# A change to a kernel

A Trainium2 kernel in raw Bass. Each change is traced through the code before it is run; then its result is given, and at the end why.

## The inputs

From the reference program:

~~~python
D_MODEL = 1024
BATCH = 1
SEQ = 1024
DEPTH = 1
CHUNK = 64
Q_BLOCK = 128
PLE_DIM = 256
D_FF = 4 * D_MODEL
EPS = 1e-6
GLA_HEADS = 4
GLA_DK = D_MODEL // 16
GLA_DV = D_MODEL // 8
GLA_GATE_RANK = 16
GLA_TAU = 16.0
GLA_WIDTH = GLA_HEADS * GLA_DV
MLA_HEADS = 8
MLA_NOPE = 64
MLA_ROPE = 32
MLA_V = 64
MLA_QK = MLA_NOPE + MLA_ROPE
MLA_Q_RANK = 256
MLA_KV_RANK = 128
MLA_WIDTH = MLA_HEADS * MLA_V
ROPE_THETA = 10000.0
D_MIX = GLA_WIDTH + MLA_WIDTH
IN_SPLITS = (GLA_HEADS * GLA_DK, GLA_HEADS * GLA_DK, GLA_WIDTH, GLA_GATE_RANK,
             GLA_WIDTH, MLA_Q_RANK, MLA_KV_RANK, MLA_ROPE)
D_IN = (GLA_HEADS * GLA_DK * 2 + GLA_WIDTH * 2 + GLA_GATE_RANK
        + MLA_Q_RANK + MLA_KV_RANK + MLA_ROPE)
CTX_LEN = 256
GRID_W = 64
N_MIXERS = 3
N_ATTN = (DEPTH + 2) // N_MIXERS
N_FNET = (DEPTH + 1) // N_MIXERS
N_RWKV = DEPTH // N_MIXERS
NORM_EPS = 1e-6
DA_HEADS = 8
DA_HEAD_DIM = D_MODEL // DA_HEADS // 2
ROPE_BASE = 10000.0
SUBLN_EPS = 1e-5
FN_GROUPS = 8
def setup_inputs(seed=0):
    out = dict(first_inputs(seed))
    for name, value in second_inputs(seed + 1).items():
        if name != "x":
            out[name + "_2"] = value
    return out
def setup_inputs(seed=0):
    import zlib
    import numpy as np
    out = dict(_drawn_inputs(seed))
    spreads = {}
    factors = {'gla_gate_b': 3.049,
     'mla_q_norm': 7.237,
     'mla_kv_norm': 3.843,
     'qk_norm_q': 6.832,
     'qk_norm_k': 6.745,
     'ple_norm': 4.795,
     'b_ple_gate': 4.874,
     'ctx_2': 8.0,
     'c_ctx_2': 7.507,
     'norm_gain_2': 8.0,
     'ada_b_2': 8.0,
     'final_gain_2': 7.722,
     'da_lam_q_2': 8.0,
     'da_lam_k_2': 8.0,
     'da_subln_gain_2': 22.15}
    for name, (base, spread) in spreads.items():
        noise = np.random.default_rng([zlib.crc32(name.encode()), seed]).standard_normal(out[name].shape)
        drawn = base * np.exp(spread * noise) if base else spread * noise
        out[name] = jnp.asarray(drawn.astype(out[name].dtype))
    for name, factor in factors.items():
        out[name] = (out[name] * factor).astype(out[name].dtype)
    return out
~~~

## The kernel

This version passes the check below. Parts that the changes do not touch are left out, as marked.

~~~python
from contextlib import ExitStack
import concourse.bass as bass
from concourse import mybir
F32 = mybir.dt.float32
F32R = mybir.dt.float32r
I32 = mybir.dt.int32
ALU = mybir.AluOpType
ACT = mybir.ActivationFunctionType
AX = mybir.AxisListType
P = 128
S = 1024
D = 1024
TT = S // P
KT = D // P
NCOL = 512
HALVES = S // NCOL
# ... lines 17 to 25 left out
SLOTS = 4
# ... lines 27 to 128 left out
class Weights:
    def __init__(self, chip, name, ctx, groups, done=None):
# ... lines 131 to 135 left out
        self.loaded = [c.sem(f"{name}_w_loaded{i}", ctx) for i in range(SLOTS)]
# ... lines 137 to 141 left out
        self.first = [sum(len(x) for x in groups[:g]) for g in range(len(groups) + 1)]
# ... lines 143 to 145 left out
    def load_chunk(self, sp, n):
# ... lines 147 to 150 left out
        for piece in (ap if isinstance(ap, list) else [ap]):
            w = piece.shape[1]
            sp.dma_start(self.stage[:, n % SLOTS, at:at + w], piece).then_inc(self.loaded[n % SLOTS], 16)
# ... lines 154 to 160 left out
    def split_hi(self, act, n):
        g, k, _ = self.chunks[n]
        act.wait_ge(self.loaded[n % SLOTS], 16 * self._loads(n))
# ... lines 164 to 193 left out
class GlaFirst:
# ... lines 195 to 198 left out
    def __init__(self, chip, ctx):
        c = chip
        self.c, self.nc = c, c.nc
        sb = lambda n, s, dt=F32: c.sb("gf_" + n, s, dt, ctx=ctx, side="right")
        sem = lambda n: c.sem("gf_" + n, ctx)
        UT, NQ = self.UT, self.NQ
        self.qk = sb("qk", [P, 2, 2, UT])
        self.diff = sb("diff", [P, 2, UT])
        self.glowT = sb("glowT", [GR, S])
        self.w2, self.gb = sb("w2", [GR, 2 * P]), sb("gb", [P, 2])
        self.reset, self.low, self.mag, self.b, self.expn = (sb(x, [P, UT]) for x in ("reset", "low", "mag", "b", "expn"))
        self.dec = sb("dec", [P, 2, 4])
        self.cond_in, self.cond = sb("cond_in", [P, KT, 2]), sb("cond", [P, KT, 32])
        with ExitStack() as up:
            up_sb = lambda n, s: c.sb("pp_" + n, s, F32R, ctx=up, side="right")
            self.cT = up_sb("cT_hi", [P, 2, 3, P]), up_sb("cT_lo", [P, 2, 3, P])
            self.wq = up_sb("wq_hi", [P, 2, 768]), up_sb("wq_lo", [P, 2, 768])
            self.wk = up_sb("wk_hi", [P, 1024]), up_sb("wk_lo", [P, 1024])
        self.qs, self.ks = sb("qs", [P, NQ + 1, UT]), sb("ks", [P, NQ + 1, UT])
        self.expo = sb("expo", [P, 2, UT])
        sb("expo_rest", [P, UT])
        self.q, self.k = self.qk[:, 0], self.qk[:, 1]
        (self.loaded, self.qk_loaded, self.reset_ready, self.gl_turned, self.gl_ready, self.pre_ready, self.mag_ready,
         self.low_ready, self.ln_ready, self.b_ready, self.diff_ready, self.exp_ready, self.q_used, self.k_used,
         self.act_done, self.dve_done, self.cond_loaded, self.cond_zero, self.cond_ready) = (
            sem(x) for x in ("loaded", "qk_loaded", "reset_ready", "gl_turned", "gl_ready", "pre_ready", "mag_ready",
                             "low_ready", "ln_ready", "b_ready", "diff_ready", "exp_ready", "q_used", "k_used",
                             "act_done", "dve_done", "cond_loaded", "cond_zero", "cond_ready"))
    def difference(self, slot, block_len, ref, sign=1):
        bb = self.b[:].rearrange("p (n t) -> p n t", t=block_len)
        rr = bb[:, :, ref:ref + 1].to_broadcast([P, self.UT // block_len, block_len])
        o = self.diff[:, slot].rearrange("p (n t) -> p n t", t=block_len)
        return self.nc.vector.tensor_tensor(o, bb, rr, ALU.subtract) if sign > 0 else \
            self.nc.vector.tensor_tensor(o, rr, bb, ALU.subtract)
    def turn_low(self, pe, half, bank, zc, ident):
        if half:
            pe.wait_ge(self.gl_ready, half)
        for i in range(4):
            last = self.nc.tensor.transpose(bank[0:GR, i * P:(i + 1) * P], zc[:, 4 * half + i, 0:GR], ident[:])
        last.then_inc(self.gl_turned, 1)
    def gates(self, pe, bank):
        pe.wait_ge(self.gl_ready, 2)
        pe.wait_ge(self.loaded, 32)
        self.nc.tensor.matmul(bank[:], self.w2[:, 0:P], self.glowT[:, 0:self.UT], start=True, stop=True)\
            .then_inc(self.pre_ready, 1)
    def low_out(self, act, half, bank):
        act.wait_ge(self.gl_turned, half + 1)
        self.nc.scalar.activation(self.glowT[:, half * NCOL:(half + 1) * NCOL], bank[0:GR, :], ACT.Copy)\
            .then_inc(self.gl_ready, 1)
    def logarithm(self, act, bank):
        act.wait_ge(self.pre_ready, 1)
        self.nc.scalar.activation(self.mag[:], bank[:], ACT.Abs, bias=self.gb[:, 0:1]).then_inc(self.mag_ready, 1)
        act.wait_ge(self.mag_ready, 1)
        self.nc.scalar.activation(self.mag[:], self.mag[:], ACT.Exp, scale=-1.0).then_inc(self.act_done, 1)
        act.wait_ge(self.act_done, 1)
        self.nc.scalar.activation(self.mag[:], self.mag[:], ACT.Ln, bias=1.0).then_inc(self.ln_ready, 1)
    def level(self, act, i):
        act.wait_ge(self.diff_ready, i + 1)
        if i == 2:
            act.wait_ge(self.q_used, 1)
            act.wait_ge(self.k_used, 1)
        self.nc.scalar.activation(self.diff[:, i % 2], self.diff[:, i % 2], ACT.Abs).then_inc(self.act_done, 1)
        act.wait_ge(self.act_done, 2 + i)
        self.nc.scalar.activation(self.expo[:, i % 2], self.diff[:, i % 2], ACT.Exp, scale=-1.0 / self.TAU)\
            .then_inc(self.exp_ready, 1)
    def both_signs(self, act):
        act.wait_ge(self.diff_ready, 4)
        act.wait_ge(self.q_used, 2)
        act.wait_ge(self.k_used, 2)
        self.nc.scalar.activation(self.expo[:, 1], self.diff[:, 1], ACT.Exp, scale=1.0 / self.TAU)\
            .then_inc(self.exp_ready, 1)
        self.nc.scalar.activation(self.expn[:], self.diff[:, 1], ACT.Exp, scale=-1.0 / self.TAU).then_inc(self.exp_ready, 1)
    def across(self, act):
        act.wait_ge(self.q_used, 3)
        act.wait_ge(self.k_used, 3)
        self.nc.scalar.activation(self.expo[:, 0], self.b[:], ACT.Exp, scale=1.0 / self.TAU).then_inc(self.exp_ready, 1)
        act.wait_ge(self.diff_ready, 5)
        act.wait_ge(self.q_used, 4)
        self.nc.scalar.activation(self.expo[:, 1], self.diff[:, 0], ACT.Exp, scale=1.0 / self.TAU)\
            .then_inc(self.exp_ready, 1)
    def decayed_query(self, dve, i, need, src):
        dve.wait_ge(self.exp_ready, need)
        self.nc.vector.tensor_tensor(self.qs[:, i], self.q[:, 0], src, ALU.mult).then_inc(self.q_used, 1)
# ... lines 282 to 292 stand in the diff
        dve.wait_ge(self.dve_done, 1)
        dve.wait_ge(self.reset_ready, 2)
        nc.vector.tensor_tensor_scan(self.b[:], self.reset[:], self.low[:], 0.0, ALU.mult, ALU.add).then_inc(self.b_ready, 1)
        dve.wait_ge(self.b_ready, 1)
        self.difference(0, 2 * self.LEVELS[0], self.LEVELS[0] - 1).then_inc(self.diff_ready, 1)
        self.difference(1, 2 * self.LEVELS[1], self.LEVELS[1] - 1).then_inc(self.diff_ready, 1)
    def upper_levels(self, dve):
        self.decayed_query(dve, 0, 1, self.expo[:, 0])
        self.difference(0, 2 * self.LEVELS[2], self.LEVELS[2] - 1).then_inc(self.diff_ready, 1)
        self.decayed_query(dve, 1, 2, self.expo[:, 1])
        self.difference(1, 16, 7).then_inc(self.dve_done, 1)
        dve.wait_ge(self.dve_done, 2)
        self.nc.vector.tensor_scalar(self.diff[:, 1], self.diff[:, 1], 80.0 * self.TAU, -80.0 * self.TAU, ALU.min, ALU.max)\
            .then_inc(self.diff_ready, 1)
    def lower_levels(self, dve):
        self.decayed_query(dve, 2, 3, self.expo[:, 0])
        self.difference(0, P, P - 1, -1).then_inc(self.diff_ready, 1)
        self.decayed_query(dve, 3, 4, self.expo[:, 1])
    def last_level(self, dve):
        dve.wait_ge(self.exp_ready, 6)
        self.nc.vector.tensor_copy(self.dec[:, 0], self.expo[:, 0].rearrange("p (c t) -> p c t", t=P)[:, :, P - 1])\
            .then_inc(self.dve_done, 1)
        self.decayed_query(dve, 4, 6, self.expo[:, 0])
def project_and_prepare(nc, chip, a, d, first):
    c = chip
    GW = 256
    ZW = GR + MQR + MKVR + MROPE
    QW = MH * MQK // 2
    KVW = MH * (MNOPE + MV) // 2
    TWO_PI_HI, TWO_PI_MID, TWO_PI_LO = 6.28125, 0.0019350051879882812, 3.0199159819e-07
    w_in = a["w_in"][0]
    g_low = GH * GDK * 2 + GH * GDV
    g_r = g_low + GR
    c_q = g_r + GH * GDV
    first_col = [None, 0, GW, g_r, g_r + GW, NCOL, NCOL + GW]
    GATE = (3, 4)
    FEATURE = (1, 2)
    GROUPS = len(first_col)
    outs = [(g, o) for g in range(GROUPS) for o in range(4 if g in FEATURE else TT)]
    halves_of = lambda g: 2 if g == 0 or g in FEATURE else 1
    slots = [(n, part) for n, (g, o) in enumerate(outs) for part in range(halves_of(g))]
    first_out = [min(n for n, (x, _) in enumerate(outs) if x == g) for g in range(GROUPS)]
    Z = 2 * TT
    START = 5
    PERIOD = 7
# ... lines 338 to 345 stand in the diff
    with ExitStack() as ctx:
        sb = lambda n, s, dt=F32: c.sb("pp_" + n, s, dt, ctx=ctx)
        sem = lambda n: c.sem("pp_" + n, ctx)
        free = c.H[:].rearrange("p a n -> p (a n)")
        zc = free[:, 0:TT * ZW].rearrange("p (t n) -> p t n", t=TT)
        at = TT * ZW
        nrm = free[:, at:at + 4 * MH * MQK].rearrange("p (b q h n) -> p b q h n", b=2, q=2, h=MH)
        w_f = free[:, at:at + 3 * 1024].rearrange("p (m n) -> p m n", m=3)
        at += 3 * 1024
        junk = free[:, at:at + 1280]
        with ExitStack() as early:
            rows = c.sb("pp_rows", [P, 4, D], ctx=early)
            scaled = c.sb("pp_scaled", [P, 2, D], ctx=early)
        qk_hi = sb("qk_hi", [MQK, 2, MH, P], F32R)
        qk_lo = sb("qk_lo", [MQK, 2, MH, P], F32R)
        ring = sb("ring", [P, RING, NCOL])
        gain_row = first.diff[:].rearrange("p a n -> p (a n)")
        x_mean, x_rstd = sb("x_mean", [P, TT]), sb("x_rstd", [P, TT])
        (cT_hi, cT_lo), (wq_hi, wq_lo), (wk_hi, wk_lo) = first.cT, first.wq, first.wk
        zjunk = sb("zjunk", [P, MQR])
        cn = sb("cn", [P, 2, 384])
        ss = sb("ss", [P, TT, 3])
        ssm = sb("ssm", [P, TT, 2])
        rstd = sb("rstd", [P, TT, 2])
        gc = sb("gc", [P, 3])
        gq, gk = sb("gq", [P, MQK]), sb("gk", [P, MQK])
        pos_i = sb("pos_i", [P, TT], I32)
        pos = sb("pos", [P, TT])
        freq = sb("freq", [P, 16])
        with ExitStack() as early:
            ang, t1, t2 = (c.sb(f"pp_{x}", [P, TT, 16], ctx=early) for x in ("ang", "t1", "t2"))
            turn_i = c.sb("pp_turn_i", [P, TT, 16], I32, ctx=early)
        v_lo = sb("v_lo", [P, MH, MV], F32R)
        cos, sin = sb("cos", [P, TT, 16]), sb("sin", [P, TT, 16])
        rop = sb("rop", [P, 2, 4, MH, 16])
        ssh, msh, rsh = sb("ssh", [P, 2, 2, MH]), sb("msh", [P, 2, 2, MH]), sb("rsh", [P, 2, 2, MH])
        v_hi = sb("v_hi", [P, MH, MV], F32R)
        stage = first.qk[:].rearrange("p a b n -> p (a b) n")
        piece_stage = stage.rearrange("p a (b n) -> p (a b) n", b=2)
        w_hi, w_lo = sb("w_hi", [P, KT, 2 * GW], F32R), sb("w_lo", [P, KT, 2 * GW], F32R)
        up_bank = c.banks("pp_up", ctx, 4)
        c_bank, turn_bank = c.banks("pp_turn", ctx, 2)
        p_bank = c.banks("pp_ps", ctx, 2)
        x_loaded = [sem(f"x_loaded{t}") for t in range(TT)]
        gain_loaded = sem("gain_loaded")
        x_squared, x_mean_ready, x_rstd_ready, x_scaled, x_turned, x_hi_ready, x_lo_ready = (
            sem(n) for n in ("x_squared", "x_mean_ready", "x_rstd_ready", "x_scaled", "x_turned", "x_hi_ready", "x_lo_ready"))
        z_loaded = [sem(f"z_loaded{i}") for i in range(SLOTS)]
        w_loaded = [sem(f"w_loaded{i}") for i in range(2 * SLOTS)]
        w_hi_ready, w_lo_ready = sem("w_hi_ready"), sem("w_lo_ready")
        result_ready, copied = sem("result_ready"), sem("copied")
        stored = [sem(f"stored{i}") for i in range(RING)]
        loaded, norm_gains_loaded = sem("loaded"), sem("norm_gains_loaded")
        u_loaded = [sem(f"u_loaded{n}") for n in range(3)]
        u_hi_ready, u_split = sem("u_hi_ready"), sem("u_split")
        dve_step, pool_step = sem("dve_step"), sem("pool_step")
        ss_ready, rstd_ready = sem("ss_ready"), sem("rstd_ready")
        c_scaled, c_turned, c_hi, c_lo = sem("c_scaled"), sem("c_turned"), sem("c_hi"), sem("c_lo")
        table_arg, table_ready = sem("table_arg"), sem("table_ready")
        up_q_ready, up_k_ready, norm_read = sem("up_q_ready"), sem("up_k_ready"), sem("norm_read")
        squares, head_ss, mean_ready, head_rstd, v_hi_ready, v_lo_ready = (
            sem(x) for x in ("squares", "head_ss", "mean_ready", "head_rstd", "v_hi_ready", "v_lo_ready"))
        roped, turned, hi_ready, lo_ready = sem("roped"), sem("turned"), sem("hi_ready"), sem("lo_ready")
        q_out, v_out = sem("q_out"), sem("v_out")
        block = ctx.enter_context(nc.Block())
        u_rows = [a["mla_w_uq"][0, 0:P, :], a["mla_w_uq"][0, P:2 * P, :], a["mla_w_ukv"][0]]
        u_dst = [(wq_hi[:, 0], wq_lo[:, 0]), (wq_hi[:, 1], wq_lo[:, 1]), (wk_hi[:], wk_lo[:])]
        tok_of = lambda t: slice(t * P, (t + 1) * P)
        def head_bank(t, m):
            return up_bank[0] if t == TT - 1 and m % 2 else turn_bank
        def x_bank(t, b):
            return up_bank[2 * (t % 2) + b] if t < 4 else turn_bank
        def turned_at(s):
            if s < 2:
                return [(s + 1, 0), (s + 1, 1)]
            t, b = divmod(s + 4, 2)
            return [(t, b)] if t < TT else []
        def squared_at(s):
            return s + 2 if s < 2 else s // 2 + 3 if s % 2 == 0 and s < 10 else None
        def width(g):
# ... lines 426 to 432 left out
        def result(n):
            g, o = outs[n]
            bank = p_bank[n % 2]
            if g in FEATURE:
                f, h = divmod(o, HALVES)
                return bank[:], ring[:, n % RING, :], d["gqk"][2 * (g - 1) + f, :, h * NCOL:(h + 1) * NCOL]
            name = "gr" if g in GATE else "gv"
            cols = slice((g - 3) % 2 * GW, (g - 3) % 2 * GW + GW)
            return bank[:, 0:GW], ring[:, n % RING, 0:GW], d[name][o][:, cols]
# ... lines 442 to 444 left out
        def _(sp):
# ... lines 446 to 464 left out
            sp.dma_start(gc[:, 0:2], a["mla_q_norm"][0].rearrange("(k p) -> p k", p=P)).then_inc(loaded, 16)
            sp.dma_start(gc[:, 2:3], a["mla_kv_norm"][0].rearrange("(k p) -> p k", p=P)).then_inc(loaded, 16)
            sp.dma_start(gq[:], a["qk_norm_q"].to_broadcast([P, MQK])).then_inc(loaded, 16)
            sp.dma_start(gk[:], a["qk_norm_k"].to_broadcast([P, MQK])).then_inc(loaded, 16)
            sp.dma_start(pos_i[:], a["positions"][0].rearrange("(t p) -> p t", p=P)).then_inc(loaded, 16)
            sp.dma_start(freq[:], a["inv_freq"].to_broadcast([P, 16])).then_inc(loaded, 16)
# ... lines 471 to 480 left out
            sp.dma_start(first.w2[:], a["gla_gate_w2"][0]).then_inc(first.loaded, 16)
            sp.dma_start(first.gb[:], a["gla_gate_b"][0].rearrange("(k p) -> p k", p=P)).then_inc(first.loaded, 16)
# ... lines 483 to 594 left out
        def _(act):
# ... lines 596 to 608 left out
            def take(n):
# ... lines 610 to 620 left out
                bank, held, _ = result(n)
                if n - first_out[1] >= RING:
                    act.wait_ge(stored[n % RING], 16 * stores_at(n - RING))
                nc.scalar.activation(held, bank, ACT.Silu if g in GATE else ACT.Copy,
# ... lines 625 to 627 left out
            def latents_high(t):
                act.wait_ge(loaded, 16 * 6)
                act.wait_ge(c_turned, t + 1)
                for j in range(3):
                    nc.scalar.activation(cT_hi[:, t % 2, j, :], c_bank[:, j * P:(j + 1) * P], ACT.Copy,
# ... lines 633 to 680 left out
            for s in range(STEPS):
# ... lines 682 to 713 left out
                if s in LOW_TURNS:
                    first.low_out(act, LOW_TURNS.index(s), c_bank)
                if s == CONDITION:
# ... lines 717 to 719 left out
                if s == LOGARITHM:
                    act.preload_act_table_set("natural_log_exp_and_others")
                    act.wait_ge(first.loaded, 32)
                    first.logarithm(act, c_bank)
                if s == UPPER:
# ... lines 725 to 727 left out
                if s == LOWER:
                    first.level(act, 2)
                    first.both_signs(act)
                if s == ACROSS:
# ... lines 732 to 738 left out
        def _(dve):
# ... lines 740 to 752 left out
            def latents_low(t):
                dve.wait_ge(c_hi, 3 * t + 3)
                for j in range(3):
                    nc.vector.scalar_tensor_tensor(
                        out=cT_lo[:, t % 2, j, :], in0=c_bank[:, j * P:(j + 1) * P], scalar=gc[:, j:j + 1],
# ... lines 758 to 785 left out
                steps[0] += 1
                dve.wait_ge(squares, 4 * t + 4)
                step(nc.vector.tensor_reduce(out=ssh[:, b, 1], in_=junk[:, 768:1280].rearrange("p (h n) -> p h n", h=MH),
                                             op=ALU.add, axis=AX.X))
                nc.vector.tensor_scalar(ssh[:, b, 1], ssh[:, b, 1], ss[:, t, 2:3], None, ALU.add).then_inc(head_ss, 1)
            def values_low(t):
                dve.wait_ge(v_hi_ready, 2 * t + 2)
                for g in range(2):
                    last = nc.vector.tensor_tensor(
                        v_lo[:, 4 * g:4 * g + 4, :],
                        up_bank[2 + g][:].rearrange("p (h n) -> p h n", h=4)[:, :, MNOPE:],
                        v_hi[:, 4 * g:4 * g + 4, :].bitcast(F32), ALU.subtract)
                last.then_inc(v_lo_ready, 1)
            def normed(t):
                b = t % 2
                dve.wait_ge(head_rstd, t + 1)
                rs = rsh[:, b]
                for g in range(2):
                    hs = slice(4 * g, 4 * g + 4)
                    nc.vector.tensor_tensor(nrm[:, b, 0, hs], up_bank[g][:, 0:QW].rearrange("p (h n) -> p h n", h=4),
                                            rs[:, 0, hs].unsqueeze(2).to_broadcast([P, 4, MQK]), ALU.mult)\
                        .then_inc(norm_read, 1)
                    nc.vector.tensor_tensor(nrm[:, b, 1, hs, 0:MNOPE],
                                            up_bank[2 + g][:].rearrange("p (h n) -> p h n", h=4)[:, :, 0:MNOPE],
                                            rs[:, 1, hs].unsqueeze(2).to_broadcast([P, 4, MNOPE]), ALU.mult)\
                        .then_inc(norm_read, 1)
                step(nc.vector.tensor_tensor(nrm[:, b, 1, :, MNOPE:],
                                             zc[:, t, 400:432].unsqueeze(1).to_broadcast([P, MH, MROPE]),
                                             rs[:, 1].unsqueeze(2).to_broadcast([P, MH, MROPE]), ALU.mult))
            def rope(t, q):
                b = t % 2
                g = (gq, gk)[q]
                x = nrm[:, b, q]
                dve.wait_ge(norm_read, 4 * t + 4)
                step(nc.vector.tensor_tensor(x, x, g[:].unsqueeze(1).to_broadcast([P, MH, MQK]), ALU.mult))
                x1, x2 = x[:, :, 64:80], x[:, :, 80:96]
                cs = cos[:, t].unsqueeze(1).to_broadcast([P, MH, 16])
                sn = sin[:, t].unsqueeze(1).to_broadcast([P, MH, 16])
                for m, (u, v) in enumerate(((x1, cs), (x2, sn), (x2, cs), (x1, sn))):
                    nc.vector.tensor_tensor(rop[:, b, m], u, v, ALU.mult).then_inc(dve_step, 1)
                steps[0] += 4
                dve.wait_ge(dve_step, steps[0])
                nc.vector.tensor_tensor(x1, rop[:, b, 0], rop[:, b, 1], ALU.subtract).then_inc(roped, 1)
                nc.vector.tensor_tensor(x2, rop[:, b, 2], rop[:, b, 3], ALU.add).then_inc(roped, 1)
            def low(t, m):
                q, g = divmod(m, 2)
                dve.wait_ge(hi_ready, 4 * t + m + 1)
                nc.vector.tensor_tensor(qk_lo[:, q, 4 * g:4 * g + 4, :],
                                        head_bank(t, m)[0:MQK].rearrange("p (h n) -> p h n", h=4),
                                        qk_hi[:, q, 4 * g:4 * g + 4, :].bitcast(F32), ALU.subtract).then_inc(lo_ready, 1)
            def scale_x(t):
                dve.wait_ge(x_rstd_ready, t + 1)
                nc.vector.scalar_tensor_tensor(out=scaled[:, t % 2], in0=rows[:, t % 4], scalar=x_rstd[:, t:t + 1],
                                               in1=gain_row, op0=ALU.mult, op1=ALU.mult).then_inc(x_scaled, 1)
            def x_low(t, b):
                dve.wait_ge(x_hi_ready, 2 * t + b + 1)
                nc.vector.tensor_tensor(c.Xlo.halves[b][:, :, tok_of(t)],
                                        x_bank(t, b)[:].rearrange("p (j n) -> p j n", j=4),
                                        c.Xhi.halves[b][:, :, tok_of(t)].bitcast(F32), ALU.subtract).then_inc(x_lo_ready, 1)
            dve.wait_ge(gain_loaded, 16)
            for t in range(4):
                scale_x(t)
                if t:
                    for b in range(2):
                        x_low(t - 1, b)
            dve.wait_ge(loaded, 16 * 6)
            tables()
            scale_x(4)
            for b in range(2):
                x_low(3, b)
            latents_scaled(0)
            x_low(4, 0)
            latents_scaled(1)
            x_low(4, 1)
            scale_x(5)
            latents_low(0)
            x_low(5, 0)
            scale_x(6)
            x_low(5, 1)
            dve.wait_ge(table_ready, 2)
# ... lines 866 to 871 stand in the diff
                if t >= 1:
                    low(t - 1, 0)
                if t < TT:
                    values_low(t)
                if t == 0:
                    x_low(6, 1)
                if t >= 1:
                    low(t - 1, 1)
# ... lines 880 to 886 stand in the diff
                    first.upper_levels(dve)
                if t == 0:
                    x_low(7, 0)
                if t + 1 < TT:
# ... lines 891 to 906 stand in the diff
        def _(pe):
            def project(s):
                n, part = slots[s]
                g, o = outs[n]
                parts = halves_of(g)
                bank = p_bank[n % 2][:, 0:NCOL if g in FEATURE else width(g)]
                if part == 0 and n >= 2:
                    pe.wait_ge(copied, n - 1)
                if g == 0:
                    pe.wait_ge(x_lo_ready, 2 * o + part + 1)
                for k in range(part * KT // parts, (part + 1) * KT // parts):
                    if o == 0:
                        pe.wait_ge(w_lo_ready, g * KT + k + 1)
                    cols = columns(g)
                    if g in FEATURE:
                        f, h = divmod(o, HALVES)
                        ws = slice(cols.start + f * P, cols.start + (f + 1) * P)
                        ah, al = w_hi[:, k, ws], w_lo[:, k, ws]
                        bh, bl = (x[:, k, h * NCOL:(h + 1) * NCOL] for x in (c.Xhi, c.Xlo))
                    else:
                        ah, al = (x[:, k, o * P:(o + 1) * P] for x in (c.Xhi, c.Xlo))
                        bh, bl = w_hi[:, k, cols], w_lo[:, k, cols]
                    nc.tensor.matmul(bank, ah, bh, start=k == 0, stop=False, skip_group_check=True)
                    nc.tensor.matmul(bank, ah, bl, start=False, stop=False, skip_group_check=True)
                    last = nc.tensor.matmul(bank, al, bh, start=False, stop=k == KT - 1, skip_group_check=True)
                if part == parts - 1:
                    last.then_inc(result_ready, 1)
            def turn_latents(t):
                pe.wait_ge(c_scaled, 2 * t + 2)
                if t:
# ... lines 937 to 942 stand in the diff
            def queries_up(t):
                pe.wait_ge(c_lo, 3 * t + 3)
                if t:
                    pe.wait_ge(norm_read, 4 * t)
                else:
                    pe.wait_ge(u_split, 3)
                    pe.wait_ge(x_lo_ready, 2 * 4)
                for g in range(2):
                    last = product(nc, up_bank[g][:, 0:QW],
                                   [((cT_hi[:, t % 2, k], cT_lo[:, t % 2, k]),
                                     (wq_hi[:, k, g * QW:(g + 1) * QW], wq_lo[:, k, g * QW:(g + 1) * QW]))
                                    for k in range(2)], QW)
                last.then_inc(up_q_ready, 1)
            def keys_up(t):
                if t:
                    pe.wait_ge(v_lo_ready, t)
                for g in range(2):
                    last = product(nc, up_bank[2 + g][:],
                                   [((cT_hi[:, t % 2, 2], cT_lo[:, t % 2, 2]),
                                     (wk_hi[:, g * KVW:(g + 1) * KVW], wk_lo[:, g * KVW:(g + 1) * KVW]))], KVW)
                last.then_inc(up_k_ready, 1)
            def turn(t, m):
                q, g = divmod(m, 2)
                pe.wait_ge(roped, 4 * t + 2 * (q + 1))
                read = 4 * t + m - (1 if t == TT - 1 and m else 0)
                pe.wait_ge(*((lo_ready, read) if read else (x_lo_ready, 2 * TT)))
                for h in range(4):
                    last = nc.tensor.transpose(head_bank(t, m)[0:MQK, h * P:(h + 1) * P], nrm[:, t % 2, q, 4 * g + h, :],
                                               c.ident[:])
                last.then_inc(turned, 1)
            def turn_x(t, b):
                pe.wait_ge(x_scaled, t + 1)
                if t in (2, 3):
                    pe.wait_ge(x_lo_ready, 2 * (t - 2) + b + 1)
                elif 2 * t + b > 8:
                    pe.wait_ge(x_lo_ready, 2 * t + b)
                for j in range(4):
                    last = nc.tensor.transpose(x_bank(t, b)[:, tok_of(j)], scaled[:, t % 2, tok_of(4 * b + j)], c.ident[:])
                last.then_inc(x_turned, 1)
            for b in range(2):
                turn_x(0, b)
            for s in range(STEPS):
                if s < len(slots):
                    project(s)
                for t, b in turned_at(s):
                    turn_x(t, b)
                if s >= START:
                    t, r = piece(s)
                    if r == 0 and t < TT:
                        queries_up(t)
                    if r == 1 and t < TT:
                        keys_up(t)
                    if r == 4 and t + 1 < TT:
                        turn_latents(t + 1)
                    if r in (2, 3, 5, 6) and t >= 1:
                        turn(t - 1, (2, 3, 5, 6).index(r))
                if s in LOW_TURNS:
                    if s == LOW_TURNS[0]:
                        pe.wait_ge(c_lo, 3 * (TT - 1))
                    first.turn_low(pe, LOW_TURNS.index(s), c_bank, zc, c.ident)
                if s == GATES:
                    first.gates(pe, c_bank)
def gated_linear_attention(nc, chip, a, d, first):
    c = chip
    CH = 4
    UT = first.UT
    UNITS = [(h, p) for h in range(TT // CH) for p in range(GH // 2)]
    LEVELS, TAU, NQ = first.LEVELS, first.TAU, first.NQ
    CHUNKS = len(UNITS) * CH
    MOD_AT = 2
    BLOCKS = ([(0, 0, P, 0, P)] + [(1, at, 64, 0, 64) for at in range(0, P, 64)] +
              [(NQ - 1, at, 32, 0, 32) for at in range(0, P, 32)] + [(2, at, 16, 16, 16) for at in range(0, P, 32)])
    with ExitStack() as ctx:
        sb = lambda n, s, dt=F32: c.sb("gla_" + n, s, dt, ctx=ctx)
        sem = lambda n: c.sem("gla_" + n, ctx)
        qs, ks = (first.qs, sb("qs", [P, NQ + 1, UT])), (first.ks, sb("ks", [P, NQ + 1, UT]))
        q, k = (first.q, sb("q", [P, 2, UT])), (first.k, sb("k", [P, 2, UT]))
        ada_row = sb("ada_row", [P, 2, NCOL])[0:2]
        expo = first.expo
        with ExitStack() as later:
# ... lines 1023 to 1026 left out
        glowT, w2, gb = first.glowT, first.w2, first.gb
        gain = sb("gain", [P, 1])
        causal = sb("causal", [P, P])
        reset, low, mag, b, diff, expn, dec = (first.reset, first.low, first.mag, first.b, first.diff, first.expn, first.dec)
# ... lines 1031 to 1049 left out
        pre_ready = first.pre_ready
        act_step, dve_step, pool_step = sem("act_step"), sem("dve_step"), sem("pool_step")
        mag_ready, low_ready, ln_ready, b_ready = first.mag_ready, first.low_ready, first.ln_ready, first.b_ready
# ... lines 1053 to 1143 left out
        def _(act):
# ... lines 1145 to 1150 left out
            def prep(u, part):
                h, p = UNITS[u]
                if part == 0:
                    act.wait_ge(pre_ready, u + 1)
                    if u:
                        act.wait_ge(b_ready, u)
                    nc.scalar.activation(mag[:], banks[0][:], ACT.Abs, bias=gb[:, p:p + 1]).then_inc(mag_ready, 1)
                    act.wait_ge(mag_ready, u + 1)
# ... lines 1159 to 1225 left out
        def _(dve):
# ... lines 1227 to 1232 left out
            def prep(u, part):
# ... lines 1234 to 1240 left out
                if part == 0:
                    dve.wait_ge(mag_ready, u + 1)
                    nc.vector.tensor_scalar(low[:], banks[0][:], gb[:, p:p + 1], 0.0, ALU.add, ALU.min)\
                        .then_inc(low_ready, 1)
                    dve.wait_ge(low_ready, u + 1)
                    dve.wait_ge(ln_ready, u + 1)
                    step(nc.vector.tensor_tensor(low[:], low[:], mag[:], ALU.subtract))
                    if u:
                        dve.wait_ge(exp_ready, 7 * u)
                    nc.vector.tensor_tensor_scan(b[:], reset[:], low[:], 0.0, ALU.mult, ALU.add).then_inc(b_ready, 1)
# ... lines 1251 to 1349 left out
        def _(pe):
            def gates(u):
                h, p = UNITS[u]
                if u:
                    pe.wait_ge(low_ready, u)
                if u >= 3:
                    pe.wait_ge(lo_ready, 2 * (u - 2))
                nc.tensor.matmul(banks[0][:], w2[:, p * P:(p + 1) * P], glowT[:, h * UT:(h + 1) * UT],
                                 start=True, stop=True).then_inc(pre_ready, 1)
# ... lines 1359 to 1405 left out
            def out(u, hd):
                pe.wait_ge(o_done, (u + 1) * CH)
                ahead = min(u + 3, len(UNITS))
                pe.wait_ge(mag_ready, ahead)
                pe.wait_ge(low_ready, ahead)
# ... lines 1411 to 1451 left out
def latent_attention(nc, chip, a, d):
# ... lines 1453 to 1457 left out
    G = U // 2
# ... lines 1459 to 1472 left out
    def products(g):
        r = 2 * g % PER
        out = []
        for base, place, keys in ((W, 0, QT - r), (0, QT - r, r + 2)):
            for j in range(keys):
                skip = P if j == keys - 1 else 0
                for low in (False, True):
                    out.append((slice(base + skip, base + W), j, place + j, skip, low, j == 0 and not low))
        return out
    with ExitStack() as ctx:
# ... lines 1483 to 1559 left out
        def _(pe):
# ... lines 1561 to 1598 left out
            def values(n):
# ... lines 1600 to 1610 left out
                for cols, j, place, skip, low, first in (todo[cut:] if half else todo[:cut]):
                    if low:
# ... lines 1613 to 1682 left out
        def _(dve):
# ... lines 1684 to 1691 left out
            def low(u, i):
# ... lines 1693 to 1704 left out
            for n in STEPS:
                if 0 <= n + 2 < U:
                    row_min(n + 2, 1)
                if 0 <= n < U:
                    low(n, 0)
                    low(n, 1)
                if n + 3 < U:
                    row_min(n + 3, 0)
                if 0 <= n < U:
                    low(n, 2)
# ... lines 1715 to 1722 left out
def residual_to_differential(nc, chip, a, d):
    c = chip
    G = D_FF // NCOL
    FT = NCOL // P
    PK = 2
    UP, DOWN = FT * HALVES, TT * HALVES
    UPS, DOWNS, GATES = G * UP, G * DOWN, HALVES * TT
# ... lines 1730 to 1767 left out
    with ExitStack() as ctx:
# ... lines 1769 to 1800 left out
        loaded = [sem(f"loaded{i}") for i in range(SLOTS)]
# ... lines 1802 to 1877 left out
        def _(sp):
            def load(n):
                if n >= SLOTS:
                    sp.wait_ge(w_lo_ready, n - SLOTS + 1)
                sp.dma_start(stage[:, n % SLOTS], rows(n)).then_inc(loaded[n % SLOTS], 16)
# ... lines 1883 to 2018 left out
        def _(act):
            def split(n):
                act.wait_ge(loaded[n % SLOTS], 16 * (n // SLOTS + 1))
# ... lines 2022 to 2162 left out
        def _(dve):
# ... lines 2164 to 2225 left out
            def gated(n):
# ... lines 2227 to 2234 left out
                if n + 2 < GATES:
# ... lines 2236 to 2249 left out
            for n in range(GATES):
# ... lines 2251 to 2276 left out
            def low(n):
# ... lines 2278 to 2285 left out
            for n in range(N):
                if n - 1 in rope_index:
                    low(n - 1)
                if n in rope_index:
                    rotate(n)
                elif has_low[n]:
                    low(n)
        @block.tensor
        def _(pe):
# ... lines 2295 to 2304 left out
            def by_tile(bank, t, slot, signal, first=None):
                product(nc, bank[:], [((c.Xhi[:, k, tok_of(t)], c.Xlo[:, k, tok_of(t)]),
# ... lines 2307 to 2383 left out
            for n in range(GATES):
                project(n)
                if n + 3 < GATES:
# ... lines 2387 to 2390 left out
            def result(n):
# ... lines 2392 to 2400 left out
                elif n in (1, 3, 4):
                    pe.wait_ge(logit_ready, GATES - 2 + (1, 3, 4).index(n))
                elif n in (2, 5):
                    pe.wait_ge(mul_ready, GATES - 1 + (2, 5).index(n))
# ... lines 2405 to 2428 left out
def differential_attention(nc, chip, a, d):
# ... lines 2430 to 2439 left out
    with ExitStack() as ctx:
# ... lines 2441 to 2596 left out
        def _(dve):
# ... lines 2598 to 2616 left out
            def low(n, i):
# ... lines 2618 to 2630 left out
            for n in STEPS:
                if 0 <= n + 2 < N:
                    row_min(n + 2, 1)
                if 0 <= n < N:
                    low(n, 0)
                    low(n, 1)
# ... lines 2637 to 2642 left out
                if 0 <= n < N:
                    low(n, 2)
def head_norm_project(nc, chip, a, d, out):
# ... lines 2646 to 2654 left out
    with ExitStack() as ctx:
# ... lines 2656 to 2851 left out
        def _(dve):
# ... lines 2853 to 2869 left out
            def low(n):
# ... lines 2871 to 2875 left out
            def add(n):
# ... lines 2877 to 2879 left out
                bank = banks[n % QT2][:]
                nc.vector.tensor_tensor(bank, bank, gate[:, cols], ALU.mult).then_inc(gated, 1)
                dve.wait_ge(gated, n + 1)
                nc.vector.tensor_tensor(c.H[:, t, cols], c.H[:, t, cols], bank, ALU.add).then_inc(added, 1)
# ... lines 2884 to 2889 left out
            for h in range(DH):
# ... lines 2891 to 2893 left out
                if h:
                    low(h - 1)
            low(DH - 1)
# ... lines 2897 to 2908 left out
            low(DH)
            add(QT2 + 3)
            for h in range(2, DH):
# ... lines 2912 to 2914 left out
                low(DH + h - 1)
            low(N - 1)
# ... lines 2917 to 2948 left out
        first = GlaFirst(c, held)
# ... lines 2950 to 2997 left out
~~~

## The check

Each version is built for the chip and then run in the instruction-level simulator with its race detector on. The run must end, and the outputs must be finite and agree with the reference within bounds. A version can fail by a data race, a semaphore race, a deadlock, NaN or inf, wrong values, a read of memory that it has not written, or a refusal by the build. The simulator fills memory that was never written with NaN and refuses most reads of bytes that still belong to an earlier tile. The race detector takes semaphore waits and drains, with what follows from them, as order. Queue order serves between TensorE's matmuls and transposes, except in the row-tile case below; on another engine it does not order a compute instruction's write after an earlier compute instruction's read, whatever the distance. It also counts as data races, when nothing orders them, two engines on one PSUM bank and 32-partition quadrant, reads included; two matmuls from different row tiles of one tiling mode into one bank and quadrant; and two Pool instructions in which different Q7 cores both read or both write the same 16 partitions, the cores being counted from each operand's start partition. A wait on an engine's compute instruction covers its earlier compute instructions. Most reads of SBUF or PSUM bytes last written under another tensor's name are refused, padding included.

## Change 1, to the kernel above

~~~diff
--- before.py
+++ after.py
@@ -282,11 +282,13 @@
     def decayed_key(self, pool, i, need, src):
         pool.wait_ge(self.exp_ready, need)
         self.nc.gpsimd.tensor_tensor(self.ks[:, i], self.k[:, 0], src, ALU.mult).then_inc(self.k_used, 1)
-    def running_sum(self, dve, bank):
-        nc = self.nc
+    def gate_low(self, dve, bank):
         dve.wait_ge(self.loaded, 32)
         dve.wait_ge(self.mag_ready, 1)
-        nc.vector.tensor_scalar(self.low[:], bank[:], self.gb[:, 0:1], 0.0, ALU.add, ALU.min).then_inc(self.low_ready, 1)
+        self.nc.vector.tensor_scalar(self.low[:], bank[:], self.gb[:, 0:1], 0.0, ALU.add, ALU.min)\
+            .then_inc(self.low_ready, 1)
+    def running_sum(self, dve):
+        nc = self.nc
         dve.wait_ge(self.low_ready, 1)
         dve.wait_ge(self.ln_ready, 1)
         nc.vector.tensor_tensor(self.low[:], self.low[:], self.mag[:], ALU.subtract).then_inc(self.dve_done, 1)
@@ -338,8 +340,8 @@
     STEPS = START + 1 + PERIOD * (TT + 1)
     RING = 4
     LOAD_FIRST = 56
-    LOW_TURNS, GATES = (47, 48), 49
-    CONDITION, LOGARITHM, UPPER, LOWER, ACROSS = 47, 50, 57, 60, 62
+    LOW_TURNS, GATES = (46, 47), 48
+    CONDITION, LOGARITHM, UPPER, LOWER, ACROSS = 47, 49, 57, 61, 65
     def piece(s):
         i = s - START
         return (-1, 4) if i == 0 else divmod(i - 1, PERIOD)
@@ -866,6 +868,8 @@
             for t in range(TT + 1):
                 if t < TT:
                     sums_of(t)
+                if t == TT - 2:
+                    first.gate_low(dve, c_bank)
                 if t == 0:
                     x_low(6, 0)
                     scale_x(7)
@@ -880,7 +884,7 @@
                 if t < TT:
                     normed(t)
                 if t == TT - 2:
-                    first.running_sum(dve, c_bank)
+                    first.running_sum(dve)
                 if t == TT - 1:
                     dve.wait_ge(first.qk_loaded, 32)
                     dve.wait_ge(up_k_ready, TT)
@@ -891,16 +895,16 @@
                     latents_low(t + 1)
                 if t == 0:
                     x_low(7, 1)
+                if t == TT:
+                    first.last_level(dve)
                 if t >= 1:
                     low(t - 1, 2)
                     low(t - 1, 3)
                 if t < TT:
                     rope(t, 0)
-                    if t == TT - 1:
-                        first.lower_levels(dve)
                     rope(t, 1)
                 if t == TT - 1:
-                    first.last_level(dve)
+                    first.lower_levels(dve)
                 if t + 2 < TT:
                     latents_scaled(t + 2)
         @block.tensor
@@ -937,6 +941,7 @@
                     pe.wait_ge(c_lo, 3 * t)
                 if t == TT - 1:
                     pe.wait_ge(first.low_ready, 1)
+                    pe.wait_ge(first.mag_ready, 1)
                 for j in range(3):
                     last = nc.tensor.transpose(c_bank[:, j * P:(j + 1) * P], cn[:, t % 2, j * P:(j + 1) * P], c.ident[:])
                 last.then_inc(c_turned, 1)
~~~

### Trace

1. The hunks, in order.
 - `running_sum` is split. `gate_low(dve, bank)` keeps the waits on `loaded` and `mag_ready` and the read of the bank into `low`. `running_sum(dve)` keeps the rest.
 - `LOW_TURNS, GATES` go from 47, 48, 49 to 46, 47, 48. `LOGARITHM` goes 50→49, `LOWER` 60→61, `ACROSS` 62→65. `CONDITION` 47 and `UPPER` 57 stay.
 - The vector queue calls `gate_low` at t = 6, straight after `sums_of(6)`.
 - `running_sum` loses its bank argument; its place after `normed(6)` stays.
 - `last_level` moves from the end of t = 7 into t = 8, between `low(7, 1)` and `low(7, 2)`. `lower_levels` moves behind `rope(7, 1)`.
 - `turn_latents(7)` gains a wait on `mag_ready` 1.

2. Step numbers. `piece(s)` gives s = 6 + 7t + r, and STEPS = 5 + 1 + 63 = 69. So 45 is (5,4), 46 is (5,5), 47 is (5,6), 48 is (6,0), 49 is (6,1), 52 is (6,4), 57 is (7,2), 61 is (7,6), 64 is (8,2), 65 is (8,3) and 67 is (8,5). Every new constant is below 69, so no event is dropped.

3. Is `c_bank` free at s = 46? `turn_latents(6)` runs at s = 45. PE at 46 executes `turn(4, 2)`, then `pe.wait_ge(c_lo, 3 * (TT - 1))`, 21. `latents_low` adds three per tile by PE's own count `3 * t + 3`, so 21 means that `latents_low(6)` has finished reading, and it waited on `c_hi` 21, which covers the scalar reads. The first transpose is ordered after every reader.

4. Can that wait be met one step earlier? `latents_low(6)` stands in vector iteration t = 5, before `low(4, 2)`, so it does not need `turn(4, 2)`. Ahead of it are `low(4, 0)` and `low(4, 1)`, fed by PE turns at s = 43 and 44, and `normed(5)`, which needs `head_rstd` 6. The scalar place of `latents_high` is left out. `piece(START)` returns (-1, 4), the same r at which PE turns the latents, which points to r = 4, s = 45, ahead of `low_out` at 46. For `head_rstd`: in the passing code PE at s = 52 waited on `low_ready`, then issued behind `normed(6)`, before turning the latents that the scalar engine reads next. The rstd must therefore come before that r = 4 read. No cycle shows in the printed lines.

5. The rest of the chain. `turn_low(1)` at 47 waits `gl_ready` 1, set by `low_out(0)` at scalar step 46. `gates` at 48 waits `gl_ready` 2 and `loaded` 32, and `low_out(1)` is at scalar 47. `turn(4, 3)` at 47 waits `lo_ready` 19, from `low(4, 2)`, which follows `latents_low(6)` and depends on nothing later. `queries_up(6)` at 48 waits `c_lo` 21 and `norm_read` 24, that is `normed(5)`. The `w2` load sits in the sp queue beside left-out lines, and its moment cannot be fixed from them. The gates matmul contracts over GR rows, a different row extent from the transposes, but the wait on `gl_ready` 2 puts a completed scalar read between them.

6. `logarithm` at scalar 49 waits `pre_ready` 1, raised by the matmul at PE 48. Abs reads `c_bank` and raises `mag_ready` 1. `gate_low` waits `mag_ready` 1 before its own read of the bank, so the scalar and vector reads of one PSUM bank never overlap. A VectorE read of PSUM into SBUF is legal, and the instruction is unchanged.

7. Does `gate_low` block something that the scalar engine needs before the Abs? Behind it in t = 6 stand `low(5, 0)`, `values_low(6)`, `low(5, 1)` and `normed(6)`. PE's turns of tile 5 start at s = 50, so nothing through s = 49 waits on `low(5, ·)`. `keys_up(6)` at 49 waits `v_lo_ready` 6, from `values_low(5)`, already issued. `sums_of(6)` is ahead of `gate_low`, so `head_ss` 7 can still come. The scalar steps 48 and 49 are partly left out, but the values and norms of tile 6 are results of products issued at those very steps, and their vector readers come later. This closes as far as it can be read.

8. Next writer of `c_bank`: `turn_latents(7)` at s = 52 waits `low_ready` 1 and now `mag_ready` 1. The first already implies the second through `gate_low`. For these two waits PE at 52 needs vector progress only through `gate_low`, sooner than before.

9. `running_sum` now starts with `low_ready` 1 and `ln_ready` 1. Its subtraction reads `low` after the completed write and `mag` after Ln. It raises `dve_done` 1, then the scan follows. The removed waits on `loaded` and `mag_ready` still precede it in `gate_low`. `low` has its own allocation, outside the block reused by `up`.

10. The aliased bytes. cT, wq and wk take 1536 + 3072 + 2048 = 6656 floats. `qs`, `ks`, `expo` and the rest take (NQ+1)·1024 + 1024 + 512, also 6656 if NQ is 4. Writes there must follow `keys_up(7)` at s = 56. `UPPER` stays at 57, and vector waits `up_k_ready` TT before `upper_levels`. The moved calls are only later, so no alias race opens.

11. `lower_levels` after `rope(7, 1)`. Vector order is `upper_levels`, `low(6, 2)`, `low(6, 3)`, both ropes, then waits on `exp_ready` 3 and 4. Scalar at 61 runs `level(2)` (`diff_ready` 3, `q_used` 1, `k_used` 1) and `both_signs` (`diff_ready` 4, `q_used` 2, `k_used` 2), all fed by `upper_levels` and the Pool keys. PE at 61 waits `lo_ready` 27 from `low(6, 2)`, ahead of `lower_levels`. The new `diff[:, 0]` is written after `exp_ready` 3, so the Exp read of it is complete.

12. `last_level` in t = 8. `low(7, 0)` needs PE's `turn(7, 0)` at 64, which waits `roped` 30 and `lo_ready` 28, both met. `turn(7, 1)` at 65 also waits `lo_ready` 28. `across` at scalar 65 needs `q_used` 3 and 4 and `diff_ready` 5, all from `lower_levels` in t = 7, and `k_used` 3 from Pool. So `exp_ready` 6 does not depend on `last_level`. After it, `low(7, 2)` serves PE from s = 67, where `turn(7, 2)` waits only `lo_ready` 29, from `low(7, 0)`. Had `ACROSS` required `low(7, 2)`, a cycle would arise; it does not.

13. Counters. `exp_ready` still rises 1, 2, 3, 4, 5, 6, 7; `dve_done` 1, 2, 3; `diff_ready` 1 to 5; `q_used` 1 to 5. `expo[:, 0]` is overwritten after `q_used` 3 and `k_used` 3, and `expo[:, 1]` after `q_used` 4. The next phase sees the same totals. The Pool queue's places for `decayed_key` are left out and unchanged.

14. Weighing: the values are the same and each moved access keeps its wait. The riskiest access is the early vector read of `c_bank` in `gate_low`, closed by `dve.wait_ge(self.mag_ready, 1)` before it and by `pe.wait_ge(first.low_ready, 1)` after it. The remaining doubt is a wait cycle through left-out scalar, Pool or sp lines. The forecast is a pass.

Verdict before the run: it passes the check (chance of passing: 86 in 100).

### Result

The version passed the check. It also gave the right result on a Trainium2 chip.

## Why change 1 passed

A near version failed with a data race:

~~~text
PsumBankConflict: PSUM bank conflict (core 0): DVE READ(pp_turn0) and the earlier Activation READ(pp_turn0) both use PSUM bank 4, partitions 0-31, and nothing orders them: the earlier instruction is Activation instruction #249 and engine DVE is only synchronized with Activation instructions through #246.
Prior Instruction I-1112 : ACT Activation wait:S[gf_pre_ready]>=1 out=[dt.float32@gf_mag_set:[[512, 128], [1, 512]]] in=[dt.float32@pp_turn0_set:[[512, 128], [1, 512]], dt.float32@gf_gb_set:[[2, 128], [1, 1]], 1, 0] func=ActivationFunctionType.Abs  update:S[gf_mag_ready]++1
[cut]
~~~

From that version to this one:

~~~diff
--- before.py
+++ after.py
@@ -285,5 +285,5 @@
     def gate_low(self, dve, bank):
         dve.wait_ge(self.loaded, 32)
-        dve.wait_ge(self.pre_ready, 1)
+        dve.wait_ge(self.mag_ready, 1)
         self.nc.vector.tensor_scalar(self.low[:], bank[:], self.gb[:, 0:1], 0.0, ALU.add, ALU.min)\
             .then_inc(self.low_ready, 1)
~~~

The easiest break is the vector read of `c_bank`, now issued before `low(5, 0)`. It can start near the moment when the scalar queue's Abs reads the same bank. Both reads follow the gates matmul, and the rule counts two engines on one PSUM bank and 32-partition quadrant as a conflict, reads included. The rule comes from the check. The skill page on PSUM agrees for the chip: a ScalarE read with a VectorE read on one bank and quadrant raised the error on 20 of 20 executes.

In `gate_low` the line `dve.wait_ge(self.mag_ready, 1)` keeps the reads apart, because `mag_ready` is the Abs instruction's own completion increment.

The near version waited `pre_ready` 1 there. The matmul raises that, so the Abs read was not covered. The message names exactly this pair: `DVE READ(pp_turn0)` against Activation I-1112, which waits `S[gf_pre_ready]>=1` and updates `S[gf_mag_ready]`. The kernel before the change was guarded by the same `mag_ready` wait inside `running_sum`.

The bank's next writer, `turn_latents(7)`, waits `low_ready` 1, and `mag_ready` 1 as well.

The trace in hindsight. The forecast was right. Step 6 decided it: it names the two reads of one bank and the `mag_ready` wait between them.

Two side statements are false. Step 10, "The moved calls are only later": `gate_low` reads the bank earlier in iteration 6; it writes `low`, which lies outside the reused block. Step 12, "waits only `lo_ready` 29": `turn(7, 2)` also waits `roped` 32, raised by `rope(7, 1)` before `lower_levels`.

Steps 4, 5, 7 and 13 rested partly on left-out scalar, sp or Pool lines. The pass settles the doubt over a wait cycle and over the moment of the `w2` load, in the simulator and in the chip run.

To carry over. When a PSUM read on one engine is split off and moved earlier beside another engine's read of the same bank, check that its wait is on that other read's completion, not merely on the matmul that filled the bank.
